# A change to a kernel

A Trainium2 kernel in raw Bass. Each change is traced through the code before it is run; then its result is given, and at the end why.

## The inputs

From the reference program:

~~~python
D_MODEL = 2048
BATCH = 1
SEQ = 256
DEPTH = 1
BRANCH_WIDTH = 1024
N_BRANCH = 3
GLA_HEADS = 4
GLA_DK = 128
GLA_DV = 256
GLA_RANK = 16
GLA_TAU = 16.0
GLA_CHUNK = 64
SWA_Q_HEADS = 16
SWA_KV_HEADS = 2
SWA_HEAD_DIM = 64
SWA_WINDOW = 128
MOBA_HEADS = 8
MOBA_HEAD_DIM = 128
MOBA_BLOCK = 256
MOBA_TOPK = 3
MOBA_Q_CHUNK = 16
DEEPNORM_ALPHA = (2 * DEPTH) ** 0.25
DEEPNORM_BETA = (8 * DEPTH) ** -0.25
LN_EPS = 1e-5
RMS_EPS = 1e-6
IN_SPLITS = (
    GLA_HEADS * GLA_DK, GLA_HEADS * GLA_DK, GLA_HEADS * GLA_DV, GLA_RANK, BRANCH_WIDTH,
    SWA_Q_HEADS * SWA_HEAD_DIM, SWA_KV_HEADS * SWA_HEAD_DIM, SWA_KV_HEADS * SWA_HEAD_DIM, BRANCH_WIDTH,
    MOBA_HEADS * MOBA_HEAD_DIM, MOBA_HEADS * MOBA_HEAD_DIM, MOBA_HEADS * MOBA_HEAD_DIM, BRANCH_WIDTH,
    N_BRANCH * D_MODEL,
)
VALUE_SEGMENTS = (2, 7, 11)
D_IN = sum(IN_SPLITS)
_first_inputs = first_inputs
_narrow_inputs = first_inputs
MIX_WIDTH = D_MODEL
CONV_CH = MIX_WIDTH // 2
CONV_GROUPS = 8
CHUNK = 64
def setup_inputs(seed=0):
    out = dict(first_inputs(seed))
    for name, value in second_inputs(seed + 1).items():
        if name != "x":
            out[name + "_2"] = value
    for name, value in third_inputs(seed + 2).items():
        if name != "x":
            out[name + "_3"] = value
    return out
def setup_inputs(seed=0):
    import zlib
    import numpy as np
    out = dict(_drawn_inputs(seed))
    spreads = {}
    factors = {'swa_sinks': 3.647, 'b_i_3': 6.288}
    for name, (base, spread) in spreads.items():
        noise = np.random.default_rng([zlib.crc32(name.encode()), seed]).standard_normal(out[name].shape)
        drawn = base * np.exp(spread * noise) if base else spread * noise
        out[name] = __import__('jax').numpy.asarray(drawn.astype(out[name].dtype))
    for name, factor in factors.items():
        out[name] = (out[name] * factor).astype(out[name].dtype)
    return out
~~~

## The kernel

This version passes the check below. Parts that the changes do not touch are left out, as marked.

~~~python
import math
from contextlib import ExitStack, contextmanager
import concourse.bass as bass
from concourse import mybir
import numpy as np
F32 = mybir.dt.float32
F32R = mybir.dt.float32r
I32 = mybir.dt.int32
ALU = mybir.AluOpType
ACT = mybir.ActivationFunctionType
AX = mybir.AxisListType.X
ds = bass.ds
P = 128
S = 256
D = 2048
KT = D // P
CH = 2
TW = 512
RING = 4
AHEAD = RING - 1
# ... lines 21 to 35 left out
CONV_W, SHORT_W, GD_H = 31, 4, 8
# ... lines 37 to 58 left out
R_CM = R_GLAG + 1
T_GDNW = 2
R_ALL = 64
# ... lines 62 to 67 stand in the diff
    BA, BA_OUT, GATES, CUM = 0, 8, 10, 14
    SHORT, BUILD, INVERSE, VALUES, OUT, CONV = 48, (92, 108), (118, 130), (124, 138), 142, 150
    def head(h):
        return Slots.BUILD[h // 4] + 2 * (h % 4)
class Count:
    def __init__(self):
        self.n, self.i, self.per = {}, None, {}
    def now(self, sem, k=0):
        v = self.n.get(sem, 0)
        self.n[sem] = v + k
        return v if self.i is None else v + self.i * self.per[sem]
    def next(self, sem, k=1):
        self.now(sem, k)
        return self.now(sem)
# ... lines 82 to 91 left out
class Section:
    def __init__(self, n, chunks, first, tiles, u0):
        self.n, self.chunks, self.first, self.tiles, self.u0 = n, chunks, first, tuple(tiles), u0
    def more(self, it):
        return it * (2 * self.chunks // RING)
    def chunk(self, u, c):
        return self.first + (u ^ self.u0) * self.chunks + c
# ... lines 99 to 101 left out
def plan_weights():
    first = [("aqk", 2), ("av", 2), ("bq", 2), ("bkv", 1), ("cqk", 4), ("cv", 2), ("ag", 2), ("bg", 2),
# ... lines 104 to 109 left out
    tiles, plan, widths, landed, u0 = [0, 0], {}, [], [], 0
    for name, n in order:
        chunks = {"down2": D_FF2 // P // CH, "down3": D_FF3 // P // CH}.get(name, KT // CH)
        plan[name] = Section(n, chunks, len(widths), tiles, u0)
        total = n * (chunks + BW // P // CH) if name == "merge" else n * chunks
        for c in range(total):
            widths.append(WIDTHS.get(name, TW))
            before = landed[-RING] if len(landed) >= RING else 0
# ... lines 118 to 125 left out
def tiles_of(eng, sec, unroll=False, opens=False, closes=False):
    n, a, b = sec.n, sec.u0, 1 - sec.u0
    pairs = n // 2 - closes
    alone = pairs if unroll else min(1, pairs) if opens else 0
    if pairs - alone == 1:
        alone = pairs
    for i in range(alone):
        yield 2 * i, a, i
        yield 2 * i + 1, b, i
    if alone < pairs:
        with eng.Fori(alone, pairs) as i:
            yield 2 * i, a, i
            yield 2 * i + 1, b, i
    if closes:
        yield 2 * pairs, a, pairs
        yield 2 * pairs + 1, b, pairs
    if n % 2:
        yield n - 1, a, pairs
def build(nc, I, out):
    plan, widths, landed = plan_weights()
    ctx = ExitStack()
    with ctx:
# ... lines 148 to 156 left out
        w_hi = sb("w_hi", [P, RING, CH, TW], F32R)
        w_lo = sb("w_lo", [P, RING, CH, TW], F32R)
        xT_at = free[0]
        x_both = sb("x_both", [P, KT, 2, S], F32R)
        x_hi, x_lo = x_both[:, :, 0], x_both[:, :, 1]
        xT = sb("xT", [P, 2 * KT, S], at=xT_at)
        xtok_at = free[0]
        xtok = sb("xtok", [P, 2, D])
        xtok_r = sb("xtok_r", [P, 2, D], F32R, xtok_at)
        ln_at = free[0]
        ln_gb = sb("ln_gb", [P, 2, D])
# ... lines 168 to 193 left out
        ps = ctx.enter_context(nc.psum_tensor("ps", [P, 8, 512], F32))
# ... lines 195 to 205 left out
        eps_ln, eps_rms, one, eps_diff = cols(0, 1), cols(1, 1), cols(2, 1), cols(3, 1)
# ... lines 207 to 211 left out
        stat = cols(72, 64)
        nmax, rsum, rinv, esink = ([cols(at + k, 4) for at in (136, 432)] for k in (0, 4, 8, 12))
        tokc = cols(160, 128)
# ... lines 215 to 218 left out
        w_used = [sem(f"w_used{s}") for s in range(RING)]
# ... lines 220 to 225 left out
        par_landed, ln_landed = sem("par_landed"), sem("ln_landed")
        out_written = sem("out_written")
        iotas, ident_ready = sem("iotas"), sem("ident_ready")
        dve_order, act_order = sem("dve_order"), sem("act_order")
        table_ready, tableT_ready, table_zeroed = sem("table_ready"), sem("tableT_ready"), sem("table_zeroed")
        xTp_ready, xTp_used = sem("xTp_ready"), sem("xTp_used")
        x_cols = sem("x_cols")
        half_done = sem("half_done")
        var_ready, std_ready, rstd_ready = sem("var_ready"), sem("std_ready"), sem("rstd_ready")
# ... lines 235 to 393 left out
        def _(sp):
# ... lines 395 to 397 left out
            def load(g, more, pieces):
                if g >= RING:
                    sp.wait_ge(lo_ready[g % RING], g // RING + more)
# ... lines 401 to 415 left out
            def parameters(c):
                if c == RING:
                    sp.wait_ge(table_zeroed, 1)
                if c < RING:
                    return
                for dst, src in params[5 * (c - RING):5 * (c - RING) + 5]:
                    sp.dma_start(dst, src).then_inc(par_landed, 16)
# ... lines 423 to 437 left out
            for j in range(4):
                for b in range(3):
                    gate_at, branch_at = C_MG + b * D + j * TW, j * TW
                    for c in range(MERGE):
                        g, more = sec.first + b * MERGE + c, j * (3 * MERGE // RING)
# ... lines 443 to 446 left out
                        if b == 0 and c == 2:
                            sp.wait_ge(tile_free[sec.u0], sec.tiles[sec.u0] + 3 * j)
# ... lines 449 to 451 left out
            tile_loads("wo", I["w_o"], 0)
            w = I["w_in_2"]
            sp.dma_start(ba_w, w[:, C_BA2:C_BA2 + 16].rearrange("(k p) c -> p k c", p=P)).then_inc(ba_landed, 16)
# ... lines 455 to 458 left out
            tile_loads("wout2", I["w_out_2"], 0, order=MIXED2)
            tile_loads("gu", I["w_gate_up_2"], 0, second=D_FF2)
            tile_loads("down2", I["w_down_2"], 0)
# ... lines 462 to 471 left out
            tile_loads("va", w, C_VA, 384)
            tile_loads("om", w, C_OM, 384)
# ... lines 474 to 484 stand in the diff
        posy = area(2048 + 3 * P, P)
        @block.gpsimd
# ... lines 487 to 494 left out
        def _(pe):
            n = Count()
            def products(out, left, right, start, stop):
                first = pe.matmul(out, left[0], right[0], start=start, stop=False)
                pe.matmul(out, left[0], right[1], start=False, stop=False)
# ... lines 500 to 506 stand in the diff
                    if opens is not None:
                        normed, base = opens
                        if not normed and c in (2, 4):
                            transpose_x(range(c + 2, c + 4), normed)
                        pe.wait_ge(xTp_used, base + c + 1)
                    chunk(g + c, more)
                    x = src(c, s)
                    if kind == "wide":
                        for k in range(CH):
                            for e in range(width // P):
                                first = pe.matmul(ps[:, at + e, :], w_hi[:, s, k, e * P:(e + 1) * P],
                                                  x_both[:, c * CH + k].rearrange("p h s -> p (h s)"), start=(c == 0 and k == 0), stop=False)
                                if k == 0 and e == 0:
                                    first.then_inc(w_used[(g + c - 1) % RING], 1)
                        if turning:
                            transpose_x(range(c + 1, c + 3), True)
                        for k in range(CH):
                            for e in range(width // P):
                                last = pe.matmul(ps[:, at + e, 0:S], w_lo[:, s, k, e * P:(e + 1) * P], x_hi[:, c * CH + k, :],
                                                 start=False, stop=(c == chunks - 1 and k == CH - 1))
# ... lines 527 to 545 stand in the diff
                        for e in range(width // P if kind == "F" else 2):
                            go, end = c == 0 and k == 0, c == chunks - 1 and k == CH - 1
                            if kind == "F":
                                out, go = ps[:, 2 * u + e // 2, (e % 2) * S:(e % 2) * S + S], go and e % 2 == 0
                                end = end and (e % 2 == 1 or e == width // P - 1)
                                wv = [v[:, s, k, e * P:(e + 1) * P] for v in (w_hi, w_lo)]
                                first, last = products(out, wv, [v[:, k, :] for v in x], go, end)
                            else:
                                out = ps[:, 2 * u + e, 0:width]
                                wv = [v[:, s, k, 0:width] for v in (w_hi, w_lo)]
                                first, last = products(out, [v[:, k, e * P:(e + 1) * P] for v in x], wv, go, end)
                            if k == 0 and e == 0 and g + c > 0:
                                first.then_inc(w_used[(g + c - 1) % RING], 1)
                        if c == chunks - 1 and k == CH - 1:
                            last.then_inc(tile_done[u], 1)
                        if side is not None and (halves or k == CH - 1):
# ... lines 562 to 573 stand in the diff
            def project_opening(name, normed=True, side=None, kind="F"):
                sec, base = plan[name], n.now(xTp_used)
                if normed:
                    pe.wait_ge(tile_free[sec.u0], sec.tiles[sec.u0])
                    keep_clock(sec.u0, 8)
                    transpose_x(range(2), normed)
                    keep_clock(sec.u0, 2)
                else:
                    transpose_x(range(4), normed)
                for t, u, it in tiles_of(pe, sec, side is not None, opens=True):
                    first = isinstance(t, int) and t == 0
# ... lines 585 to 587 left out
            def in_parts(parts):
                n.now(y_part, 4)
                def src(c, s):
                    pe.wait_ge(y_part, parts[c])
                    at = MIXED2[c] * CH
                    return [v[:, at:at + CH, :] for v in (y_hi, y_lo)]
                return src
            def project_pieces(name, ops, side=None):
# ... lines 596 to 600 left out
                for c in range(sec.chunks):
                    g = sec.first + c
                    chunk(g, 0)
                    for k in range(CH):
                        x = [v[:, c * CH + k, :] for v in (x_hi, x_lo)]
                        banks = set()
                        for kind, col, m, bank, at in ops:
                            w = [v[:, g % RING, k, col:col + m] for v in (w_hi, w_lo)]
                            for e in range(1 if kind == "F" else 2):
                                go = c == 0 and k == 0 and bank not in banks
                                end = c == sec.chunks - 1 and k == CH - 1 and (kind, col, e) == closes[bank]
                                if kind == "F":
                                    first, last = products(ps[0:m, bank, at:at + S], w, x, go, end)
                                else:
                                    first, last = products(ps[:, bank, at + e * m:at + e * m + m],
                                                           [v[:, e * P:(e + 1) * P] for v in x], w, go, end)
                                if not banks and k == 0 and g > 0:
                                    first.then_inc(w_used[(g - 1) % RING], 1)
                                banks.add(bank)
                    if c == sec.chunks - 1:
                        last.then_inc(tile_done[u], 1)
                    if side is not None and c % 2:
# ... lines 623 to 630 stand in the diff
                    for k in range(2):
                        for t in range(2):
                            last = pe.transpose(ps[:, 4 + g % 4, k * S + t * P:k * S + (t + 1) * P].bitcast(F32R),
                                                xtok_r[:, t, (2 * g + k) * P:(2 * g + k + 1) * P], ident_r[:])
                    last.then_inc(xTp_ready, 1)
            def attention_steps(seq):
                at = {k: n.now(k) for k in (logits_used, o_used, probs_ready, probsT_out)}
# ... lines 638 to 688 left out
            def inputs_of(A):
                if A.kind == "swa":
                    pe.wait_ge(root_ready, n.next(root_ready, 2))
# ... lines 692 to 769 left out
            def spread_scales(k, src, heads, at):
                pe.wait_ge(sq3_ready, k + 1)
                pe.wait_ge(o_used, n.now(o_used))
# ... lines 773 to 786 left out
            def first_mixers():
# ... lines 788 to 840 left out
                pe.wait_ge(sq_ready, n.next(sq_ready))
# ... lines 842 to 1018 left out
            hidden = lambda c, s: (h_hi[:, s], h_lo[:, s])
# ... lines 1020 to 1022 left out
            pe.wait_ge(xTp_used, n.now(xTp_used))
# ... lines 1024 to 1051 left out
            for j in range(4):
                for b in range(3):
                    it, g, more = 3 * j + b, sec.first + b * MERGE, j * (3 * MERGE // RING)
                    pe.wait_ge(tile_free[gate], sec.tiles[gate] + it)
                    tile("T", gate, g, more, sec.chunks, stationary(x_hi, x_lo), TW)
# ... lines 1057 to 1060 left out
                    tile("T", branch, g + sec.chunks, more, MERGE - sec.chunks, stationary(y1_hi, y1_lo, 8 * b), TW)
            def merged(c, s):
                if c == 2 and n.now(m_turned, 1) == 0:
# ... lines 1064 to 1079 stand in the diff
            project("vm", "T", width=384, side=side)
            project("qkc", "F", side=side)
            project("vc", "T", side=side)
            project("qka", "F", side=side)
            project("va", "T", width=384, side=side)
            project("om", "F", width=384, side=side)
            def mixed(c, s):
# ... lines 1087 to 1096 stand in the diff
            def link(ins):
                ins.then_inc(act_order, 1)
                act.wait_ge(act_order, n.next(act_order))
            for c in range(4):
                act.dma_start(xtok[:, :, c * TW:(c + 1) * TW], I["x"].rearrange("(t p) c -> p t c", p=P)[:, :, c * TW:(c + 1) * TW])\
                   .then_inc(x_landed[c], 16)
            def split(g, more=0, rows=None):
                s, width = g % RING, TW
                if isinstance(more, int):
                    g, more = g + more * RING, 0
                    if g >= len(widths):
                        return
                    width = widths[g]
                act.wait_ge(w_landed[s], landed[g] + more * 16)
                if g >= RING:
                    act.wait_ge(w_used[s], g // RING + more)
                last = act.activation(w_hi[:, s, :, 0:width], ring[:, s, :, 0:width], ACT.Copy)
# ... lines 1114 to 1132 stand in the diff
                def before(c):
                    if t is None:
                        if 0 < c < 3:
                            take_x(range(2 * c + 2, 2 * c + 4))
                    elif c in (0, 1):
                        take_x(range(2 * c, 2 * c + 2))
                    elif c in (3, 5):
# ... lines 1140 to 1143 left out
            def prime_hidden(name):
                for c in range(AHEAD):
                    s = (plan[name].first + c) % RING
                    act.activation(h_hi[:, s], hid[:, c * CH:(c + 1) * CH, :], ACT.Copy).then_inc(h_primed_hi, 1)
            def take_x(groups):
                for g in groups:
                    act.wait_ge(xTp_ready, n.next(xTp_ready))
                    act.activation(x_hi[:, 2 * g:2 * g + 2, :], ps[:, 4 + g % 4, :].rearrange("p (a s) -> p a s", a=2), ACT.Copy)\
                       .then_inc(xh_ready, 1)
            def load_ln(g, b):
                act.dma_start(ln_gb[:, 0, :], g.to_broadcast([P, D])).then_inc(ln_landed, 16)
                act.dma_start(ln_gb[:, 1, :], b.to_broadcast([P, D])).then_inc(ln_landed, 16)
# ... lines 1156 to 1164 left out
            def exp_steps(seq):
# ... lines 1166 to 1170 left out
                for s in range(4 * len(seq) + (8 if late else 6)):
                    g, u = (s - 2) // 4, (s - 2) % 4
                    if u < 2 and 0 <= g < len(seq):
# ... lines 1174 to 1178 left out
                        for t, (c0, c1) in enumerate(((0, P), (P, 384))):
# ... lines 1180 to 1184 left out
                            sums = {} if A.kind == "mlstm" else {"accum_out": rsum[e][:, k:k + 1]}
                            last = act.activation(A.p[:, u, c0:c1], A.sm[:, u, c0:c1], ACT.Exp,
                                                  bias=nmax[e][:, k:k + 1], **sums)
# ... lines 1188 to 1197 left out
            def third_mixers():
# ... lines 1199 to 1204 left out
                act.activation(t_ef, t_ef, ACT.Ln, bias=one).then_inc(log_ready, 1)
# ... lines 1206 to 1216 left out
                act.wait_ge(o_used, n.next(o_used, len(first_pairs) + mls.pairs))
# ... lines 1218 to 1259 left out
            def first_mixers():
# ... lines 1261 to 1264 left out
                act.activation(a_e[:, 0], a_e[:, 0], ACT.Ln, bias=one).then_inc(gla_act, 1)
# ... lines 1266 to 1294 left out
            def roots(dst, heads, scale, eps):
                for g in range(heads // 2):
                    act.wait_ge(ss_ready, n.next(ss_ready))
# ... lines 1298 to 1306 stand in the diff
                    take_x(range(2 * g, 2 * g + 2))
            def at_start(t):
                taken = opening(None)
                def before(c):
                    if t == 0:
                        taken(c)
                    elif c == 6:
# ... lines 1314 to 1339 left out
            for j in range(4):
                for b in range(3):
                    g, more = sec.first + b * MERGE + AHEAD, j * (3 * MERGE // RING)
                    for c in range(sec.chunks):
                        if c + AHEAD == sec.chunks - 1:
                            new = g - AHEAD + sec.chunks
                            act.wait_ge(lo_ready[new % RING], new // RING + more)
# ... lines 1347 to 1354 left out
                    for c in range(sec.chunks, MERGE):
                        split(g + c, more)
            def before_wo(c):
                if c == 2:
                    take_merged(3)
                if c == 4:
                    act.wait_ge(stage_over, 1)
# ... lines 1362 to 1369 stand in the diff
                sec = plan[name]
                for t, u, it in tiles_of(act, sec, opens=True, closes=True):
                    if isinstance(t, int) and t == sec.n - 2:
                        act.wait_ge(tile_free[1 - sec.u0], sec.tiles[1 - sec.u0] + 2)
                        prime_hidden("down2")
                    splits(sec, u, it, before=opening(t))
# ... lines 1376 to 1395 left out
            def second_mixers():
                for at in range(1000):
                    if at == 12:
# ... lines 1399 to 1401 left out
                        act.activation(t_e, t_e, ACT.Ln, bias=one).then_inc(gate_act, 1)
# ... lines 1403 to 1408 left out
                    for f in range(2):
                        if at == (90, 106)[f]:
                            act.wait_ge(sums2_ready, 3 + f)
                            act.activation(t_ln[:, f].rearrange("p w t c -> p (w t c)"), ps[:, 7, 16 * f:16 * f + 16], ACT.Ln,
                                           bias=eps_rms).then_inc(ln2_ready, 1)
# ... lines 1414 to 1442 left out
            def output_step(at):
# ... lines 1444 to 1454 left out
                if at == 9:
                    for half in range(2):
                        act.wait_ge(vn_mm, 5 + half)
                        r = d_osq[:, 4 * half:4 * half + 4].rearrange("p a s -> p (a s)")
                        act.activation(r, flat(4 + 2 * half), ACT.Ln, bias=eps_rms, scale=1.0 / (P * P)).then_inc(os_act, 1)
# ... lines 1460 to 1504 left out
            sec = plan["wout2"]
            def norm_rows(c):
                if c == 6:
                    act.wait_ge(stage_over, 2)
# ... lines 1509 to 1523 stand in the diff
                act.wait_ge(kif_landed, 32)
                act.activation(kif_hi[:], kif_w, ACT.Copy).then_inc(kif_hi_ready, 1)
            side = third_mixers()
            for t, u, it in tiles_of(act, plan["qkm"], True):
                splits(plan["qkm"], u, it, before=opening(t, third_rows), side=side if t else None)
            pass_by("qi", "vm", "qkc", "vc", "qka", "va", unroll=True, side=side)
            sec = plan["om"]
            for t, u, it in tiles_of(act, sec, True):
                splits(sec, u, it, side=side)
                act.wait_ge(tile_done[u], sec.taken(t)[1])
                act.activation(e_gate[:, 3 * t:3 * t + 3, :].rearrange("p a s -> p (a s)"),
                               ps[:, 2 * u:2 * u + 2, :].rearrange("p a s -> p (a s)")[:, 0:3 * S],
                               ACT.Sigmoid).then_inc(tile_free[u], 1)
# ... lines 1537 to 1544 stand in the diff
                    act.wait_ge(hid_ready, 2)
                    prime_hidden("down3")
                splits(sec, u, it, before=opening(t))
# ... lines 1548 to 1552 left out
                act.wait_ge(relu_done, t + 1)
                act.activation(hid[:, ds(4 * t, 4), :].rearrange("p a s -> p (a s)"), v, ACT.Square)\
                   .then_inc(hid_ready, 1)
# ... lines 1556 to 1563 stand in the diff
            def link(ins):
                ins.then_inc(dve_order, 1)
                dve.wait_ge(dve_order, n.next(dve_order))
# ... lines 1567 to 1570 left out
            def stt(o, a, s, b, op0, op1, **kw):
                return dve.scalar_tensor_tensor(o, a, s, b, op0, op1, **kw)
# ... lines 1573 to 1613 left out
            def split(g, more=0, rows=None):
                s, width = g % RING, TW
                if isinstance(more, int):
                    g, more = g + more * RING, 0
                    if g >= len(widths):
                        return
                    width = widths[g]
                dve.wait_ge(hi_ready[s], g // RING + 1 + more)
                last = tt(w_lo[:, s, :, 0:width], ring[:, s, :, 0:width], w_hi[:, s, :, 0:width].bitcast(F32), ALU.subtract)
                if rows is not None:
                    last = tt(h_lo[:, s], hid[:, rows:rows + CH, :], h_hi[:, s].bitcast(F32), ALU.subtract)
                last.then_inc(lo_ready[s], 1)
            def splits(sec, u, it, hidden=False, before=None, side=None, every=1, halves=False, final=False):
                for c in range(AHEAD, AHEAD + sec.chunks):
                    if before is not None:
# ... lines 1629 to 1635 stand in the diff
            def pass_by(*names, side=None, every=1):
                for name in names:
                    for t, u, it in tiles_of(dve, plan[name]):
                        splits(plan[name], u, it, side=side, every=every)
            def opening(t, name):
                def before(c):
# ... lines 1642 to 1651 left out
            def prime_hidden(name, times):
                for c in range(AHEAD):
                    s = (plan[name].first + c) % RING
                    dve.wait_ge(h_primed_hi, AHEAD * times + c + 1)
                    tt(h_lo[:, s], hid[:, c * CH:(c + 1) * CH, :], h_hi[:, s].bitcast(F32), ALU.subtract)\
                        .then_inc(h_primed, 1)
            def take_x(groups):
                for g in groups:
                    dve.wait_ge(xh_ready, n.next(xh_ready))
                    lo, hi = (v[:, 2 * g:2 * g + 2, :] for v in (x_lo, x_hi))
                    tt(lo, ps[:, 4 + g % 4, :].rearrange("p (a s) -> p a s", a=2), hi.bitcast(F32), ALU.subtract).then_inc(xTp_used, 1)
            def split_y(y, a, b):
                link(dve.tensor_copy(y_hi[:, a:b], y[:, a:b]))
                tt(y_lo[:, a:b], y[:, a:b], y_hi[:, a:b].bitcast(F32), ALU.subtract).then_inc(y_part, 1)
                dve.wait_ge(y_part, n.next(y_part))
# ... lines 1667 to 1685 left out
            def attention_steps(seq, scale, mask, y):
# ... lines 1687 to 1700 left out
                def lowered(g, u):
# ... lines 1702 to 1708 left out
                    else:
# ... lines 1710 to 1721 left out
                        stt(sm, ps[:, 4 + u, 0:384], scale(A), added, ALU.mult, ALU.add).then_inc(logits_used, 1)
# ... lines 1723 to 1732 left out
                def weights(g, u):
# ... lines 1734 to 1736 left out
                    if A.kind == "diff":
# ... lines 1738 to 1743 left out
                        stt(p0[:, P:384], p1[:, P:384], r[:, 3:4], p0[:, P:384], ALU.mult, ALU.add).then_inc(probs_ready, 1)
# ... lines 1745 to 1770 left out
                    if u < 2 and 0 <= g < len(seq) and (u == 1 or seq[g][0].outs == 2):
                        weights(g, u)
                    yield
# ... lines 1774 to 1797 stand in the diff
                    if t < sec.n - 1:
                        dve.wait_ge(tile_done[u], sec.tiles[u] + it + 1)
                        stt(xv, xv, ALPHA, ps[:, 2 * u:2 * u + 2, :], ALU.mult, ALU.add).then_inc(tile_free[u], 1)
                        dve.wait_ge(tile_free[u], sec.tiles[u] + it + 1)
                        dve.bn_stats(stat[:, 32 + 6 * t:38 + 6 * t], xv[:, 0])
                        dve.bn_stats(tokc[:, 6 * t:6 * t + 6], xv[:, 1])
# ... lines 1804 to 1824 stand in the diff
                for k in range(SHORT_W):
                    last = dve.tensor_copy(mcw[:, k, :].rearrange("p (a t) -> p a t", a=2),
                                           colp[:, 0:6, R_CM + 2 * k:R_CM + 2 * k + 2].rearrange("p t a -> p a t"))
# ... lines 1828 to 1847 left out
                stt(t_ef, t_lf, -1.0, t_lf, ALU.mult, ALU.min).then_inc(pre_ready, 1)
# ... lines 1849 to 1851 left out
                dve.tensor_reduce(lam[:, 0:2], lam_prod, AX, ALU.add).then_inc(lam_sum, 1)
# ... lines 1853 to 1902 left out
                dve.reciprocal(t_root[:, 0:12], t_root[:, 0:12]).then_inc(scale_ready, 1)
# ... lines 1904 to 1961 left out
            def lo_part3(k, a, b):
                dve.wait_ge(y3_hi, k)
                tt(y_lo[:, a:b], y3[:, a:b], y_hi[:, a:b].bitcast(F32), ALU.subtract).then_inc(y_part, 1)
            def first_mixers():
                yield
                dve.wait_ge(gla_mm, 1)
                for h in range(G_H):
                    tsc(a_b[:, h], ps[:, 4 + h // 2, (h % 2) * S:(h % 2 + 1) * S], colp[:, h, R_GLAB:R_GLAB + 1], ALU.add)\
                        .then_inc(dve_order, 1)
                dve.wait_ge(dve_order, n.next(dve_order, G_H))
                yield
                stt(a_e[:, 0], a_b, -1.0, a_b, ALU.mult, ALU.min).then_inc(gla_vec, 1)
# ... lines 1974 to 1992 left out
                def level_factors(lv):
                    half = 1 << lv
                    before, after = sides(a_b, lv)
# ... lines 1996 to 1998 left out
                    tt(right, after, mid, ALU.subtract).then_inc(gla_vec, 1)
# ... lines 2000 to 2053 left out
                dve.wait_ge(root_ready, n.next(root_ready, 2))
# ... lines 2055 to 2079 left out
            def at_start(t):
                def before(c):
# ... lines 2082 to 2156 left out
            def before_wo(c):
# ... lines 2158 to 2165 left out
            def hidden_up(name):
                sec = plan[name]
                for t, u, it in tiles_of(dve, sec, opens=True, closes=True):
# ... lines 2169 to 2171 left out
                    halves = whole(u ^ sec.u0, t + 1)
                    if u == sec.u0:
                        halves.then_inc(tile_free[u], 1)
                    else:
                        halves.then_inc(up_whole, 1)
# ... lines 2177 to 2179 left out
            def second_mixers():
                wide = wide_conv()
# ... lines 2182 to 2219 left out
            def wide_conv():
                for f in range(2):
                    for p in range(2):
                        before = n.now(wide_order, 2 * CONV_W)
                        for k in range(CONV_W):
                            for e in range(2):
# ... lines 2226 to 2229 left out
                                else:
                                    dve.wait_ge(wide_order, before + 2 * (k - 1) + e + 1)
# ... lines 2232 to 2234 left out
                        dve.wait_ge(wide_order, before + 2 * CONV_W)
            def narrow_step(at):
                if at == 0:
                    dve.wait_ge(ba_hi_ready, 1)
                    tt(ba_lo[:], ba_w, ba_hi[:].bitcast(F32), ALU.subtract).then_inc(ba_ready, 1)
# ... lines 2240 to 2242 left out
                if at == Slots.GATES:
# ... lines 2244 to 2246 left out
                    stt(t_e, t_ba, -1.0, t_ba, ALU.mult, ALU.min).then_inc(gate_pre, 1)
                if at == Slots.CUM:
# ... lines 2249 to 2251 left out
                    stt(t_g, t_x, -1.0, t_A.unsqueeze(1).to_broadcast([P, 2, 8]), ALU.mult, ALU.mult).then_inc(g_ready, 1)
# ... lines 2253 to 2268 left out
            def head_gates(f):
# ... lines 2270 to 2276 left out
                stt(t_gl[:, :, r], t_ln[:, f, 1], -0.5, t_lb[:, :, r], ALU.mult, ALU.add).then_inc(keys_ready, 1)
                dve.wait_ge(keys_ready, f + 1)
            def decays(h):
# ... lines 2280 to 2283 left out
                stt(dt[:, :, S:384], x[:, :, P:S], t_gk[:, 1, h:h + 1], causalT[:, S:384].unsqueeze(1).to_broadcast([P, 2, P]),
                    ALU.subtract, ALU.add).then_inc(dt_ready, 1)
# ... lines 2286 to 2331 left out
            def output_step(at):
# ... lines 2333 to 2335 left out
                if at == 2:
                    dve.wait_ge(vn_mm, 2)
                    dve.wait_ge(vb_ready, 2)
                    tt(d_vb[:, 1], d_vb[:, 1], flat(6), ALU.subtract).then_inc(vb_cut, 1)
# ... lines 2340 to 2347 left out
                if at == 10:
                    dve.wait_ge(os_act, 4)
                    stt(rows(8, 12), rows(8, 12), t_gw, root(0), ALU.mult, ALU.mult).then_inc(y2_done, 1)
# ... lines 2351 to 2362 left out
            def low_part(a, b, count):
                dve.wait_ge(y2_hi, count)
                tt(y_lo[:, a:b], y2[:, a:b], y_hi[:, a:b].bitcast(F32), ALU.subtract).then_inc(y_part, 1)
            def conv_norm_step(at):
                if at == 3:
                    dve.wait_ge(norm_mm, 1)
                    stt(c_acc, ps[:, 4:5, 0:S].to_broadcast([P, 8, S]), -1.0 / 1024, c_acc, ALU.mult, ALU.add).then_inc(norm_vec, 1)
# ... lines 2370 to 2416 left out
            for t, u, it in tiles_of(dve, sec, True):
                splits(sec, u, it, side=side)
# ... lines 2419 to 2422 left out
            layer_norm("wout3")
            for t, u, it in tiles_of(dve, plan["up3"], opens=True, closes=True):
                if isinstance(t, int) and t == plan["up3"].n - 2:
# ... lines 2426 to 2434 stand in the diff
    "gdn_dt_bias_2", "gdn_norm_w_2", "w_out_2", "ln1_g_2", "ln1_b_2", "w_gate_up_2", "w_down_2", "ln2_g_2",
    "ln2_b_2", "w_in_3", "conv_m_3", "b_i_3", "b_f_3", "m_norm_g_3", "lam_q1_3", "lam_k1_3", "lam_q2_3", "lam_k2_3",
# ... lines 2437 to 2457 left out
~~~

## The check

Each version is built for the chip and then run in the instruction-level simulator with its race detector on. The run must end, and the outputs must be finite and agree with the reference within bounds. A version can fail by a data race, a semaphore race, a deadlock, NaN or inf, wrong values, a read of memory that it has not written, or a refusal by the build. The simulator fills memory that was never written with NaN and refuses most reads of bytes that still belong to an earlier tile. The race detector takes semaphore waits and drains, with what follows from them, as order. Queue order serves between TensorE's matmuls and transposes, except in the row-tile case below; on another engine it does not order a compute instruction's write after an earlier compute instruction's read, whatever the distance. It also counts as data races, when nothing orders them, two engines on one PSUM bank and 32-partition quadrant, reads included; two matmuls from different row tiles of one tiling mode into one bank and quadrant; and two Pool instructions in which different Q7 cores both read or both write the same 16 partitions, the cores being counted from each operand's start partition. A wait on an engine's compute instruction covers its earlier compute instructions. Most reads of SBUF or PSUM bytes last written under another tensor's name are refused, padding included.

## Change 1, to the kernel above

~~~diff
--- before.py
+++ after.py
@@ -62,6 +62,7 @@
 MERGE = KT // CH + BW // P // CH
 WIDTHS = {"bkv": 2 * P, "va": 384, "vm": 384, "om": 384}
 W_KIF = 64 + 8 + 12
+LATE, LAST = 3, 4
 MIXED = (0, 1, 2, 6, 7, 3, 4, 5)
 MIXED2 = (4, 5, 0, 1, 2, 3, 6, 7)
 class Slots:
@@ -474,11 +475,12 @@
             tile_loads("wout3", I["w_out_3"], 0, order=MIXED)
             tile_loads("up3", I["w_up_3"], 0)
             tile_loads("down3", I["w_down_3"], 0)
-            for c in range(4):
-                sp.wait_ge(x_cols, 4 * 5 + c + 2)
-                sp.dma_start(out.rearrange("(t p) c -> p t c", p=P)[:, :, c * TW:(c + 1) * TW],
-                             xtok[:, :, c * TW:(c + 1) * TW]).then_inc(out_written, 16)
-            sp.wait_ge(out_written, 4 * 16)
+            for e in range(2):
+                for c in range(4):
+                    sp.wait_ge(x_cols, 4 * 10 + 4 * e + c + 1)
+                    sp.dma_start(out[e * P:(e + 1) * P, c * TW:(c + 1) * TW], xtok[:, e, c * TW:(c + 1) * TW])\
+                      .then_inc(out_written, 16)
+            sp.wait_ge(out_written, 8 * 16)
         posi = area(2048, P)
         posj = area(2048 + P, P)
         posx = area(2048 + 2 * P, P)
@@ -500,7 +502,7 @@
                 return first, pe.matmul(out, left[1], right[0], start=False, stop=stop)
             def chunk(g, more):
                 pe.wait_ge(lo_ready[g % RING], g // RING + 1 + more)
-            def tile(kind, u, g, more, chunks, src, width, opens=None, side=None, halves=False, at=0, normed_next=False):
+            def tile(kind, u, g, more, chunks, src, width, opens=None, side=None, halves=False, at=0, normed_next=0):
                 for c in range(chunks):
                     s = (g + c) % RING
                     turning = opens is not None and opens[0] and c in (1, 3, 5)
@@ -527,19 +529,21 @@
                         if c == chunks - 1:
                             last.then_inc(tile_done[u], 1)
                         continue
-                    if normed_next and c == chunks - 1:
+                    if c == chunks - normed_next:
                         for e in range(2):
-                            for k in range(CH):
-                                wv = [v[:, s, k, 0:width] for v in (w_hi, w_lo)]
-                                first, end = products(ps[:, 2 * u + e, 0:width], [v[:, k, e * P:(e + 1) * P] for v in x], wv,
-                                                      False, k == CH - 1)
-                                if k == 0 and e == 0:
-                                    first.then_inc(w_used[(g + c - 1) % RING], 1)
+                            for b in range(c, chunks):
+                                s = (g + b) % RING
+                                if e == 0 and b > c:
+                                    chunk(g + b, more)
+                                x = src(b, s)
+                                for k in range(CH):
+                                    wv = [v[:, s, k, 0:width] for v in (w_hi, w_lo)]
+                                    first, end = products(ps[:, 2 * u + e, 0:width], [v[:, k, e * P:(e + 1) * P] for v in x], wv,
+                                                          False, b == chunks - 1 and k == CH - 1)
+                                    if k == 0 and (b > c) == e:
+                                        first.then_inc(w_used[(g + b - 1) % RING], 1)
                             end.then_inc((half_done, tile_done[u])[e], 1)
-                        if side is not None:
-                            next(side)
-                            next(side)
-                        continue
+                        return
                     for k in range(CH):
                         if turning and k == 1:
                             transpose_x(range(c + 1, c + 3), True)
@@ -562,12 +566,12 @@
                             next(side)
             def stationary(hi, lo, at=0):
                 return lambda c, s: [v[:, at + c * CH:at + (c + 1) * CH, :] for v in (hi, lo)]
-            def project(name, kind, src=stationary(x_hi, x_lo), width=TW, side=None, unroll=False, halves=False, norm=False):
+            def project(name, kind, src=stationary(x_hi, x_lo), width=TW, side=None, unroll=False, halves=False, norm=0):
                 sec = plan[name]
-                for t, u, it in tiles_of(pe, sec, unroll or norm or side is not None):
+                for t, u, it in tiles_of(pe, sec, unroll or norm > 0 or side is not None):
                     pe.wait_ge(tile_free[u], sec.tiles[u] + it)
                     tile(kind, u, sec.chunk(u, 0), sec.more(it), sec.chunks, src, width, side=side, halves=halves,
-                         normed_next=norm and t == sec.n - 1)
+                         normed_next=norm if t == sec.n - 1 else 0)
             def keep_clock(u, times):
                 for i in range(times):
                     pe.matmul(ps[:, 2 * u, 0:S], ident, upper[:, 0:S], start=True, stop=True)
@@ -623,8 +627,12 @@
                         next(side)
             def transpose_x(groups, normed):
                 for g in groups:
-                    if normed and (g % 2 == 0 or g == 1):
-                        pe.wait_ge(x_cols, n.next(x_cols))
+                    if normed and g < 2:
+                        pe.wait_ge(x_cols, n.now(x_cols) + 3 + g)
+                    elif normed and g % 2 == 0:
+                        pe.wait_ge(x_cols, n.now(x_cols) + 4 + g)
+                        if g == 6:
+                            n.now(x_cols, 10)
                     elif g % 2 == 0 and not normed:
                         pe.wait_ge(x_landed[g // 2], 16)
                     pe.wait_ge(xTp_used, max(0, n.now(xTp_used, 1) - 3))
@@ -1064,16 +1072,16 @@
                     turn_merged(3)
                 pe.wait_ge(m_split, c // 2 + 1)
                 return stationary(m_hi, m_lo)(c, s)
-            project("wo", "T", merged, norm=True)
+            project("wo", "T", merged, norm=LATE)
             project_opening("cvg0")
             side = second_mixers()
             project("cvg1", "F", side=side, halves=True)
             project("qkv", "F", side=side, halves=True)
             project("z", "F", side=side, halves=True)
-            project("wout2", "T", in_parts((1, 1, 2, 2, 3, 3, 4, 4)), side=side, halves=True, norm=True)
+            project("wout2", "T", in_parts((1, 1, 2, 2, 3, 3, 4, 4)), side=side, halves=True, norm=LATE)
             project_opening("gu", kind="wide")
             pe.wait_ge(h_primed, AHEAD)
-            project("down2", "T", hidden, norm=True)
+            project("down2", "T", hidden, norm=LATE)
             side = third_mixers()
             project_opening("qkm", side=side)
             project("qi", "F", side=side)
@@ -1087,10 +1095,10 @@
                 pe.wait_ge(y_part, n.now(y_part) + (2, 3, 5, 5, 5, 5, 6, 6)[c])
                 at = MIXED[c] * CH
                 return [v[:, at:at + CH, :] for v in (y_hi, y_lo)]
-            project("wout3", "T", mixed, norm=True)
+            project("wout3", "T", mixed, norm=LATE)
             project_opening("up3", kind="wide")
             pe.wait_ge(h_primed, 2 * AHEAD)
-            project("down3", "T", hidden, norm=True)
+            project("down3", "T", hidden, norm=LAST)
         @block.scalar
         def _(act):
             n = Count()
@@ -1114,19 +1122,22 @@
                 if rows is not None:
                     last = act.activation(h_hi[:, s], hid[:, rows:rows + CH, :], ACT.Copy)
                 last.then_inc(hi_ready[s], 1)
-            def splits(sec, u, it, hidden=False, before=None, side=None, every=1, halves=False, final=False):
+            def splits(sec, u, it, hidden=False, before=None, side=None, every=1, halves=False, final=False, normed=False):
                 for c in range(AHEAD, AHEAD + sec.chunks):
                     if before is not None:
                         before(c - AHEAD)
+                    if normed and c == AHEAD + sec.chunks - 2:
+                        ln_root(0)
                     split(sec.chunk(u, c), sec.more(it), c % sec.chunks * CH if hidden and not (final and c >= sec.chunks) else None)
                     if side is not None and (c - AHEAD) % every == every - 1:
                         next(side)
                         if halves:
                             next(side)
-            def pass_by(*names, hidden=False, unroll=False, side=None, every=1):
+            def pass_by(*names, hidden=False, unroll=False, side=None, every=1, norm=False):
                 for name in names:
                     for t, u, it in tiles_of(act, plan[name], unroll):
-                        splits(plan[name], u, it, hidden, side=side, every=every, final=hidden and t == plan[name].n - 1)
+                        last = norm and t == plan[name].n - 1
+                        splits(plan[name], u, it, hidden, side=side, every=every, final=hidden and last, normed=last)
             def root_table():
                 act.activation(stat[:, 62:63], one, ACT.Sqrt)
             def opening(t, then=None):
@@ -1298,9 +1309,9 @@
                     last = act.activation(dst[:, 2 * g:2 * g + 2, :].rearrange("p a s -> p (a s)"), ps[:, 4 + g % 4, :],
                                           ACT.Sqrt, bias=eps, scale=scale)
                     last.then_inc(root_ready, 1)
-            def ln_roots():
+            def ln_root(e):
                 act.wait_ge(var_ready, n.next(var_ready))
-                act.activation(stat[:, 28:30], stat[:, 26:28], ACT.Sqrt, bias=eps_ln).then_inc(std_ready, 1)
+                act.activation(stat[:, 28 + e:29 + e], stat[:, 3 + 2 * e:4 + 2 * e], ACT.Sqrt, bias=eps_ln).then_inc(std_ready, 1)
             for g in range(AHEAD):
                 split(g)
                 if g < 2:
@@ -1362,8 +1373,8 @@
                     load_ln(I["ln_g"], I["ln_b"])
                     root_table()
             for t, u, it in tiles_of(act, plan["wo"], True):
-                splits(plan["wo"], u, it, before=before_wo if t == 0 else None)
-            ln_roots()
+                splits(plan["wo"], u, it, before=before_wo if t == 0 else None, normed=t == plan["wo"].n - 1)
+            ln_root(1)
             def cross_half(u):
                 act.activation(f_sg[:, u], ps[:, 4 * u:4 * u + 4, S:2 * S], ACT.Copy).then_inc(cross_out, 1)
             def hidden_gate(name):
@@ -1509,15 +1520,15 @@
                     load_ln(I["ln1_g_2"], I["ln1_b_2"])
                     root_table()
             for t, u, it in tiles_of(act, sec, True):
-                splits(sec, u, it, before=norm_rows if t == 0 else None, side=side, halves=True)
-            ln_roots()
+                splits(sec, u, it, before=norm_rows if t == 0 else None, side=side, halves=True, normed=t == sec.n - 1)
+            ln_root(1)
             hidden_gate("gu")
             u, count = plan["gu"].taken(plan["gu"].n - 1)
             act.wait_ge(tile_free[u], count)
             load_ln(I["ln2_g_2"], I["ln2_b_2"])
             root_table()
-            pass_by("down2", hidden=True, unroll=True)
-            ln_roots()
+            pass_by("down2", hidden=True, unroll=True, norm=True)
+            ln_root(1)
             def third_rows():
                 for r, name in enumerate(("lam_q1_3", "lam_k1_3", "lam_q2_3", "lam_k2_3")):
                     act.dma_start(lam_rows[:, r], I[name].to_broadcast([P, 64])).then_inc(lam_landed, 16)
@@ -1537,8 +1548,8 @@
             hi_part3(3, 9, 12)
             load_ln(I["ln1_g_3"], I["ln1_b_3"])
             root_table()
-            pass_by("wout3", unroll=True)
-            ln_roots()
+            pass_by("wout3", unroll=True, norm=True)
+            ln_root(1)
             sec = plan["up3"]
             for t, u, it in tiles_of(act, sec, opens=True, closes=True):
                 if isinstance(t, int) and t == sec.n - 2:
@@ -1556,8 +1567,8 @@
             act.wait_ge(hid_ready, sec.n)
             load_ln(I["ln2_g_3"], I["ln2_b_3"])
             root_table()
-            pass_by("down3", hidden=True, unroll=True)
-            ln_roots()
+            pass_by("down3", hidden=True, unroll=True, norm=True)
+            ln_root(1)
         @block.vector
         def _(dve):
             n = Count()
@@ -1629,7 +1640,7 @@
                         before(c - AHEAD)
                     if side is not None and (c - AHEAD) % every == every - 1:
                         next(side)
-                    if not final or c < AHEAD + sec.chunks - 1:
+                    if not final or c < AHEAD + sec.chunks - 2:
                         split(sec.chunk(u, c), sec.more(it), c % sec.chunks * CH if hidden and not (final and c >= sec.chunks) else None)
                     if halves and side is not None:
                         next(side)
@@ -1774,24 +1785,35 @@
             def inverse_roots(dst, heads):
                 dve.wait_ge(root_ready, n.next(root_ready, heads // 2))
                 link(dve.reciprocal(dst, dst))
-            def centred(c):
-                for t in range(2):
-                    xv = xtok[:, t, c * TW:(c + 1) * TW]
-                    last = stt(xv, xv, stat[:, 2 + 2 * t:3 + 2 * t], ln_gb[:, 0, c * TW:(c + 1) * TW], ALU.subtract, ALU.mult)
-                last.then_inc(dve_order, 1)
-            def scaled(c, parts=1):
-                dve.wait_ge(dve_order, n.next(dve_order))
+            def centred(c, e):
+                xv = xtok[:, e, c * TW:(c + 1) * TW]
+                stt(xv, xv, stat[:, 2 + 2 * e:3 + 2 * e], ln_gb[:, 0, c * TW:(c + 1) * TW], ALU.subtract, ALU.mult)\
+                    .then_inc(dve_order, 1)
+            def scaled(c, e, parts=1):
                 wide = TW // parts
                 for a in range(c * TW, (c + 1) * TW, wide):
-                    for t in range(2):
-                        xv = xtok[:, t, a:a + wide]
-                        last = stt(xv, xv, stat[:, 28 + t:29 + t], ln_gb[:, 1, a:a + wide], ALU.mult, ALU.add)
-                    last.then_inc(x_cols, 1)
-            def normed_cols(c):
-                centred(c)
-                scaled(c)
-            def layer_norm(name, hidden=False, before=None, side=None):
+                    xv = xtok[:, e, a:a + wide]
+                    stt(xv, xv, stat[:, 28 + e:29 + e], ln_gb[:, 1, a:a + wide], ALU.mult, ALU.add).then_inc(x_cols, 1)
+            def normed_cols(c, halves=(0, 1)):
+                for e in halves:
+                    centred(c, e)
+                dve.wait_ge(dve_order, n.next(dve_order, len(halves)))
+                for e in halves:
+                    scaled(c, e)
+            def norm_half(e, sums, parts):
+                at = stat[:, 2 + 2 * e:4 + 2 * e]
+                dve.bn_aggr(at, sums).then_inc(var_ready, 1)
+                dve.wait_ge(var_ready, n.next(var_ready))
+                if e == 0:
+                    dve.wait_ge(ln_landed, n.next(ln_landed, 32))
+                centred(0, e)
+                dve.wait_ge(std_ready, n.next(std_ready))
+                dve.reciprocal(stat[:, 28 + e:29 + e], stat[:, 28 + e:29 + e]).then_inc(dve_order, 1)
+                dve.wait_ge(dve_order, n.next(dve_order, 2))
+                scaled(0, e, parts)
+            def layer_norm(name, hidden=False, before=None, side=None, ends=False):
                 sec = plan[name]
+                parts = 1 if ends else 2
                 for t, u, it in tiles_of(dve, sec, True):
                     splits(sec, u, it, hidden, before=before if t == 0 else None, side=side, halves=True, final=t == sec.n - 1)
                     xv = xtok[:, :, t * TW:(t + 1) * TW]
@@ -1804,21 +1826,18 @@
                         continue
                     dve.wait_ge(half_done, n.next(half_done))
                     link(stt(xv[:, 0], xv[:, 0], ALPHA, ps[:, 2 * u, :], ALU.mult, ALU.add))
-                    dve.bn_stats(stat[:, 32 + 6 * t:38 + 6 * t], xv[:, 0])
+                    link(dve.bn_stats(stat[:, 32 + 6 * t:38 + 6 * t], xv[:, 0]))
+                    norm_half(0, stat[:, 32:56], parts)
+                    if ends:
+                        for c in range(1, 4):
+                            normed_cols(c, (0,))
+                    else:
+                        split(sec.chunk(u, AHEAD + sec.chunks - 2), sec.more(it))
                     dve.wait_ge(tile_done[u], sec.tiles[u] + it + 1)
                     stt(xv[:, 1], xv[:, 1], ALPHA, ps[:, 2 * u + 1, :], ALU.mult, ALU.add).then_inc(tile_free[u], 1)
                     dve.wait_ge(tile_free[u], sec.tiles[u] + it + 1)
-                    last = dve.bn_stats(tokc[:, 6 * t:6 * t + 6], xv[:, 1])
-                link(last)
-                dve.bn_aggr(stat[:, 2:4], stat[:, 32:56])
-                link(dve.bn_aggr(stat[:, 4:6], tokc[:, 0:24]))
-                dve.tensor_copy(stat[:, 26:28], stat[:, 3:6:2]).then_inc(var_ready, 1)
-                dve.wait_ge(ln_landed, n.next(ln_landed, 32))
-                centred(0)
-                dve.wait_ge(std_ready, n.next(std_ready))
-                dve.reciprocal(stat[:, 28:30], stat[:, 28:30]).then_inc(rstd_ready, 1)
-                dve.wait_ge(rstd_ready, n.next(rstd_ready))
-                scaled(0, 2)
+                    link(dve.bn_stats(tokc[:, 6 * t:6 * t + 6], xv[:, 1]))
+                    norm_half(1, tokc[:, 0:24], parts)
             def third_mixers():
                 dve.wait_ge(kif_hi_ready, 1)
                 tt(kif_lo[:], kif_w, kif_hi[:].bitcast(F32), ALU.subtract).then_inc(kif_ready, 1)
@@ -2426,9 +2445,9 @@
                     prime_hidden("down3", 1)
                 splits(plan["up3"], u, it, before=opening(t, "up3"))
                 whole(u ^ plan["up3"].u0, plan["gu"].n + t + 1).then_inc(tile_free[u], 1)
-            layer_norm("down3", hidden=True)
+            layer_norm("down3", hidden=True, ends=True)
             for c in range(1, 4):
-                normed_cols(c)
+                normed_cols(c, (1,))
 _INS = [
     "x", "w_in", "gla_w_up", "gla_b", "gla_norm_g", "swa_sinks", "b_merge", "w_branch", "w_o", "ln_g", "ln_b", "w_in_2",
     "conv_dw_w_2", "conv_dw_b_2", "conv_ln_g_2", "conv_ln_b_2", "gdn_conv_w_2", "gdn_A_log_2",
~~~

### Trace

1. The hunks in order:
   - Constants `LATE, LAST = 3, 4`.
   - SP: output DMAs per token half, on `x_cols` 41 to 48, with `out_written` to 128.
   - PE `tile`: the last 3 or 4 chunks run half 0 first (bank 2u, `half_done`), then half 1 (bank 2u+1, `tile_done`).
   - PE `project`: an integer `norm`.
   - PE `transpose_x`: new `x_cols` counts.
   - PE calls: LATE four times, LAST for down3.
   - ACT: `splits`, `pass_by` and `ln_root(e)`, on `var_ready`, `std_ready`, stat 3/5 and 28/29.
   - ACT calls follow.
   - DVE `splits`: the final tile skips two splits.
   - DVE: `norm_half`, `centred`, `scaled`, and `ends` for down3.

2. `x_cols` per norm. In a middle norm, `scaled(0, 0, 2)` gives 1 and 2, and `scaled(0, 1, 2)` gives 3 and 4. `normed_cols` for columns 1, 2, 3 then gives 6, 8, 10. PE waits base+3 for g=0 (columns 0..255 of both halves) and base+4 for g=1 (256..511). It waits base+6, +8, +10 for g=2, 4, 6, and the base moves by 10 at g=6. Each turned column range is covered in both halves. Four such norms reach 40. The calls inside `opening` are left out. The old total of 5 per norm, with the old SP base of 4 * 5, matches three `normed_cols(c)` calls.

3. Last norm, `parts` = 1. Half 0 gives 41 (column 0) and 42..44. Half 1 gives 45, then 46..48. SP waits `40 + 4e + c + 1`, the same numbers. Shapes are [128,512] on both sides, and 8 DMAs give 128. DVE writes half 1 of `xtok` while half 0 is being read out, so no byte is shared.

4. PE tail for wo, chunks 8: c = 5 enters the new block. Half 0 runs b = 5, 6, 7, with `chunk(g + b)` for 6 and 7; chunk 5 was already waited for. Then half 1 runs the same three. `(b > c) == e` releases chunk 4 at e=0, b=5, chunk 5 at e=1, b=6, and chunk 6 at e=1, b=7. Chunk 7 is left to the next section's first matmul, as for any tile. Could a release come too early? Chunk 5's last use is e=1, b=5, k=1, just before the releasing matmul, and the Trainium skill's TensorE page says matmuls complete in program order. One release per slot per chunk is kept.

5. Zero `normed_next`: `c == chunks` never holds, so normal tiles are untouched. Accumulation: the first flag was given at c=0, the tail passes False, and stop comes only at b = chunks-1, k = 1. The half increment sits on that last matmul. DVE reads bank 2u while PE writes 2u+1. These are different banks, so no collision.

6. Does calling the source functions twice at c=5 disturb state? `merged` alters `m_turned` only at c == 2, `in_parts` and `mixed` only wait, and `hidden` takes the passed slot `s`. No counter shifts.

7. Can half 0 starve? It needs chunks 5, 6, 7 resident in three of four slots. Chunk 7 sits in chunk 3's slot, already free when chunk 4 began. For LAST the block opens at chunks-4. Chunk chunks-1 needs the slot of chunks-5, which the first tail matmul releases before `chunk(g + b)` for that chunk. ACT and DVE both split it before any norm wait (`ln_root(0)` is at index chunks+1). It proceeds.

8. Next-section splits. ACT's last-tile loop runs c = 3..10. At c = 9 `ln_root(0)` comes first, then split 9, then split 10. DVE splits up to 8, then waits `half_done`, gives `var_ready`, waits `std_ready`, and splits 9 (`AHEAD + chunks - 2`). Split 8 needs chunk 4 released, at the start of the tail. Split 9 on ACT needs chunk 5 released, in half 1, which waits for nothing from DVE or ACT. DVE's split 9 then follows `hi_ready`, and `tile_done` follows too. Split 10 was already outside the old loop, so its place in the left-out opening lines is unaltered. For down3 splits beyond `widths` return at once. No cycle.

9. Side steps of wout2: PE drops six side steps in its last tile. Are any needed? `in_parts` demands `y_part` 4 at chunks 6 and 7 of the very first wout2 tile, and ACT waits `stage_over` 2 at c == 6 of tile 0. The mixer output is therefore finished three tiles earlier, and the final steps carry no work that the output waits on. Side bodies in the left-out lines cannot be checked further. The ACT steps now behind `ln_root(0)` fall under the same argument.

10. DVE dependencies. Half 0's `stt` is linked, and its `bn_stats` is linked, which covers tiles 0..2 as well. `bn_aggr` writes stat 2:4 and is waited on through `var_ready`. `centred(0, 0)` overwrites `xtok` only after the statistics have been read. ACT reads stat 3, writes 28, and gives `std_ready`. DVE waits, takes the reciprocal, then waits for both `dve_order` increments (`n.next(dve_order, 2)`) before `scaled`. Half 1 uses stat 4:6, var 5 and column 29. `tokc` is linked too.

11. Reuse across norms: ACT's write of stat 28 or 29 follows a `var_ready` that comes after DVE's earlier reads. `bn_aggr` follows DVE waits later than its old reads, and `std_ready` covers ACT's old read. `ln_gb` is awaited once, at e == 0, for both loads, and half 1 comes later. For `ends`, `normed_cols(c, (0,))` counts one `dve_order` increment and touches column 3 of half 0 only after its linked `stt` and `bn_stats`.

12. ACT `pass_by`: `last` requires `norm`. Every hidden call passes norm=True, so `final` stays as before. `var_ready` and `std_ready` go up twice per norm; `var_ready` is waited on twice on both engines, `std_ready` twice on DVE.

13. Nothing found fails. The riskiest new access is ACT overwriting the slot of chunk 5 while half 1 might still read it. It is closed by `if k == 0 and (b > c) == e` placing the release after the last use. The riskiest wait, `ln_root(0)` before split 9, is closed by half 0 needing only chunks already split. The remaining doubt is in the left-out opening and side lines. The forecast is a pass.

Verdict before the run: it passes the check (chance of passing: 85 in 100).

### Result

The version passed the check. It also gave the right result on a Trainium2 chip.

## Why change 1 passed

A near version failed with a data race:

~~~text
RaceCondition: Single-core race (core 0)
READ(xtok_r_55) without proper synchronization with prior op WRITE(xtok_54) which is DVE instruction #771, but this READ is only synchronized with DVE instructions through #769.
[cut]
~~~

From that version to this one:

~~~diff
--- before.py
+++ after.py
@@ -531,10 +531,10 @@
                         continue
                     if c == chunks - normed_next:
-                        first_half = [(c, s, x)]
-                        for b in range(c + 1, chunks):
-                            chunk(g + b, more)
-                            first_half.append((b, (g + b) % RING, src(b, (g + b) % RING)))
                         for e in range(2):
-                            for b, s, x in first_half:
+                            for b in range(c, chunks):
+                                s = (g + b) % RING
+                                if e == 0 and b > c:
+                                    chunk(g + b, more)
+                                x = src(b, s)
                                 for k in range(CH):
                                     wv = [v[:, s, k, 0:width] for v in (w_hi, w_lo)]
@@ -631,5 +631,5 @@
                         pe.wait_ge(x_cols, n.now(x_cols) + 3 + g)
                     elif normed and g % 2 == 0:
-                        pe.wait_ge(x_cols, n.now(x_cols) + 2 + g)
+                        pe.wait_ge(x_cols, n.now(x_cols) + 4 + g)
                         if g == 6:
                             n.now(x_cols, 10)
~~~

The easiest place to break is the count on which the PE turns the normalised rows. After this change a middle norm raises `x_cols` ten times. `scaled(0, 0, 2)` gives 1 and 2, and `scaled(0, 1, 2)` gives 3 and 4. `normed_cols` for columns 1, 2 and 3 ends at 6, 8 and 10, one increment per token half.

Group 2 transposes columns 512 to 767 of both halves, which lie in column block 1, so it needs 6. The line `pe.wait_ge(x_cols, n.now(x_cols) + 4 + g)` gives 6, 8 and 10 for g = 2, 4, 6. Groups 3, 5 and 7 have no wait of their own and lean on it.

The near version had `+ 2 + g`. Group 2 then passed at 4, when only block 0 was finished, while DVE was still rewriting block 1 in place. The message fits: a read of `xtok_r` is ordered with DVE only through #769, while the write to `xtok` is #771. That write is likely a `centred` or `scaled` of block 1, as the message gives no source line.

The rule comes from the check and the message: a wait on an engine's compute instruction covers its compute instructions up to the one whose increment it counts, and no later one. The other printed difference does not touch this count: the near version made the `src` calls and the `chunk` waits for the whole tail before its first matmul. With `LAST` that would also block down3, because the wait for chunk chunks-1 stood ahead of the matmul that releases its slot (step 7); the message does not report this.

The trace in hindsight. The forecast was right. Step 2 decided it, with the waits base+3, +4, +6, +8 and +10 set against the increments. Step 6 is false in "calling the source functions twice at c=5": `x = src(c, s)` runs once before the tail and `src(b, s)` once per half, so three times; its conclusion stands. Step 13 named the chunk 5 slot as the riskiest access, whereas the near version broke at the count of step 2. Step 9 rested on left-out side steps, and steps 2 and 8 on left-out `opening` lines. The pass settles those doubts for this version.

To carry over. When a change splits one signalled write into per-half signals, recount every consumer's wait against the last increment covering all the bytes it reads, including later groups that have no wait of their own.
